# A change to a kernel

A Trainium2 kernel in raw Bass. Each change is traced through the code before it is run; then its result is given, and at the end why.

## The inputs

From the reference program:

~~~python
D_MODEL = 1024
BATCH = 1
SEQ = 1024
DEPTH = 1
DEC_BATCH = 8
DEC_SEQ = 1
PAST_LEN = 4096
PAGE_SIZE = 128
N_GROUPS = 4
W_GRP = D_MODEL // N_GROUPS
HEAD_DIM = 64
H_A = W_GRP // HEAD_DIM
H_C = W_GRP // HEAD_DIM
H_M = 4
HEAD_DIM_M = W_GRP // H_M
G_B = 4
GB_DIM = W_GRP // G_B
CHUNK = 128
QBLK = 128
C_PAIRS = ((128, 1), (512, 4), (2048, 16))
C_WIN = 2048
N_MEM = 256
N_BUCKETS = 32
MAX_DIST = 2048
CONV_W = 3
D_FF = ((8 * D_MODEL // 3 + 127) // 128) * 128
FORGET_BIAS_MEAN = 2.0
EPS = 1e-6
NEG = -1e30
PROJ_WIDTHS = (W_GRP, W_GRP, W_GRP, H_A, W_GRP, W_GRP, W_GRP, W_GRP, W_GRP, W_GRP)
D_IN = sum(PROJ_WIDTHS)
kernel_name = 'hybrid_fox_sgu_dilated_mem_decoder_step'
_drawn_inputs = setup_inputs
def setup_inputs(seed: int = 0) -> dict:
    key = jax.random.key(seed)
    ks = iter(jax.random.split(key, 40))
    def nrm(shape, scale=1.0):
        return scale * jax.random.normal(next(ks), shape, jnp.float32)
    n_pages = PAST_LEN // PAGE_SIZE
    n_used = DEC_BATCH * n_pages
    n_pool = n_used + (n_used + 3) // 4
    cw = min(C_WIN, PAST_LEN)
    page_table = jax.random.permutation(next(ks), n_pool)[:n_used].reshape(DEC_BATCH, n_pages).astype(jnp.int32)
    return {
        'x_prompt': nrm((BATCH, SEQ, D_MODEL)),
        'x_sample': nrm((DEC_BATCH, DEC_SEQ, D_MODEL)),
        'mem_prompt': nrm((BATCH, N_MEM, D_MODEL)),
        'cache_a_k': nrm((DEPTH, n_pool, PAGE_SIZE, H_A, HEAD_DIM)),
        'cache_a_v': nrm((DEPTH, n_pool, PAGE_SIZE, H_A, HEAD_DIM)),
        'cache_a_logf': jax.nn.log_sigmoid(FORGET_BIAS_MEAN + nrm((DEPTH, n_pool, PAGE_SIZE, H_A))),
        'cache_c_k': nrm((DEPTH, DEC_BATCH, cw, H_C, HEAD_DIM)),
        'cache_c_v': nrm((DEPTH, DEC_BATCH, cw, H_C, HEAD_DIM)),
        'cache_mem_k': nrm((DEPTH, DEC_BATCH, N_MEM, H_M, HEAD_DIM_M)),
        'cache_mem_v': nrm((DEPTH, DEC_BATCH, N_MEM, H_M, HEAD_DIM_M)),
        'state_ffn_conv': nrm((DEPTH, DEC_BATCH, CONV_W - 1, 2 * D_FF)),
        'page_table': page_table,
        'norm_mix': 1.0 + nrm((DEPTH, D_MODEL), 0.02),
        'w_in': nrm((DEPTH, D_MODEL, D_IN), D_MODEL ** -0.5),
        'b_forget': FORGET_BIAS_MEAN + nrm((DEPTH, H_A), 0.5),
        'qk_gain': 1.0 + nrm((DEPTH, 6, HEAD_DIM), 0.02),
        'w_spatial': nrm((DEPTH, G_B, CHUNK, CHUNK), CHUNK ** -0.5),
        'b_spatial': 1.0 + nrm((DEPTH, G_B, CHUNK), 0.1),
        'rel_bias': nrm((N_BUCKETS, H_C), 0.1),
        'norm_mem': 1.0 + nrm((DEPTH, D_MODEL), 0.02),
        'w_mem_kv': nrm((DEPTH, D_MODEL, 2 * W_GRP), D_MODEL ** -0.5),
        'norm_out': 1.0 + nrm((DEPTH, D_MODEL), 0.02),
        'w_out': nrm((DEPTH, D_MODEL, D_MODEL), D_MODEL ** -0.5),
        'norm_ffn': 1.0 + nrm((DEPTH, D_MODEL), 0.02),
        'w_up': nrm((DEPTH, D_MODEL, 2 * D_FF), D_MODEL ** -0.5),
        'conv_w': nrm((DEPTH, CONV_W, 2 * D_FF), CONV_W ** -0.5),
        'conv_b': nrm((DEPTH, 2 * D_FF), 0.02),
        'w_down': nrm((DEPTH, D_FF, D_MODEL), D_FF ** -0.5),
    }
def setup_inputs(seed=0):
    import zlib
    import numpy as np
    out = dict(_drawn_inputs(seed))
    spreads = {}
    factors = {'norm_mix': 2.825,
     'norm_mem': 2.837,
     'norm_out': 3.573,
     'norm_ffn': 2.936,
     'conv_b': 5.106}
    for name, (base, spread) in spreads.items():
        noise = np.random.default_rng([zlib.crc32(name.encode()), seed]).standard_normal(out[name].shape)
        drawn = base * np.exp(spread * noise) if base else spread * noise
        out[name] = jnp.asarray(drawn.astype(out[name].dtype))
    for name, factor in factors.items():
        out[name] = (out[name] * factor).astype(out[name].dtype)
    return out
~~~

## The kernel

This version passes the check below. Parts that the changes do not touch are left out, as marked.

~~~python
import math
import numpy as np
import concourse.bass as bass
from concourse import mybir
from concourse.alu_op_type import AluOpType as ALU
from contextlib import ExitStack
P = 128
DM, SEQ, NSAMP, NMEM = 1024, 1024, 8, 256
COLS = NSAMP + SEQ
KC = DM // P
NT = SEQ // P
WG, HD, NH = 256, 64, 4
DFF = 2816
FT = DFF // P
NGRP = FT // 2
PAGES, PSZ, NPOOL = 32, 128, 320
EPS, NEG = 1e-6, -1e30
# ... lines 18 to 20 left out
NR = 2 * SEQ - 1 + P - SEQ
BLK = [(0, 512), (512, 260), (772, 512), (1284, 512), (1796, 512)]
ATT, DIL, MEMG = 0, 1, 2
NSET = 12
# ... lines 25 to 33 left out
def host_constants():
# ... lines 35 to 53 left out
    row = np.where(n > 0, np.log(np.maximum(n, 1)), NEG).astype(np.float32)
# ... lines 55 to 71 left out
def build(nc, t):
# ... lines 73 to 77 left out
    with ctx:
# ... lines 79 to 81 left out
        def at(name, shape, dt=f32, off=None):
            size = int(np.prod(shape[1:])) * 4
            size = (size + 31) // 32 * 32
            o = cur[0] if off is None else off
            if off is None:
                cur[0] += size
            assert o + size <= end, (name, o + size - end)
            return nc.alloc_sbuf_tensor_at(name, list(shape), dt, offset=o), o + size
# ... lines 90 to 112 left out
        qst, o = at("qst", [P, 2, NT, P], f32, hoff); kst, o = at("kst", [P, 2, NT, P], f32, o)
        qst0 = at("qst0", [P, NT, P], f32, u10_0)[0]
        kst0 = at("kst0", [P, NT, P], f32, 224416)[0]
        qhl, o = at("qhl", [P, 2, SEQ], f32r, o); khh, o = at("khh", [P, 2, SEQ], f32r, o)
        q1c, o = at("q1c", [P, 2, SEQ], f32r, o); klc, o = at("klc", [HD + 2, 2, SEQ], f32r, o)
        vring, o = at("vring", [P, 4, 4, WG], f32, o)
        assert o <= cur[0]
        R = cur[0]
# ... lines 121 to 129 left out
        crow, o = at("crow", [4 * NT, 3, P], f32r, o)
# ... lines 131 to 135 left out
        sqt1 = at("sqt1", [P, 516], f32, pidx_end + 4096)[0]
        rtab = at("rtab", [4, NR], f32, 224416)[0]
        relb = at("relb", [32, NH], f32, 224416 + 4608)[0]
# ... lines 139 to 160 stand in the diff
        sA, o = at("sA", [P, 8, PAGES, NH], f32, o)
        accx = at("accx", [NSAMP, 2, NH, HD], f32, o - 4096)[0]
        sacx, sq_end = at("sacx", [P, COLS], f32, o - 4096)
# ... lines 164 to 167 left out
        oS = at("oS", [NSAMP, 4, WG], f32, bias0)[0]
        qb, o = at("qb", [P, 8, WG], f32, o)
        ring, o = at("ring", [P, 4, 4, WG], f32, o)
# ... lines 171 to 193 left out
        ps = ctx.enter_context(nc.psum_tensor("ps", [P, 8, 512], f32))
# ... lines 195 to 202 left out
        ident, ones, ustr = cv("id"), cv("one"), cv("u")
# ... lines 204 to 209 left out
        scr_b = dram("scr_b", (SEQ, WG))
        scr_qs = dram("scr_qs", (3, NSAMP, WG))
        scr_r = dram("scr_r", (8, NR))
# ... lines 213 to 215 left out
        def S(name):
            if name not in sems:
                sems[name] = ctx.enter_context(nc.semaphore(name))
            return sems[name]
        units = [(5, 0), (5, 1)] + [(b, tt) for b in range(5) for tt in ["S"] + list(range(NT))]
        UI = {k: i for i, k in enumerate(units)}
        NU = len(units)
        prompt_no = {}
# ... lines 224 to 227 left out
        WID = [w for _, w in BLK] + [512]
        NORM = {0: (0, 8, 0), 3: (0, 8, 2), 4: (256, 4, 4), 5: (0, 4, 5)}
        COPY = {1: (0, 256), 4: (0, 256), 5: (256, 256)}
        norm_units = [k for k in units if k[0] in NORM]
        NI = {k: i for i, k in enumerate(norm_units)}
        dve_units = [k for k in units if k[0] in NORM or k[0] == 1]
# ... lines 234 to 253 left out
        def dve_last(k):
            return max([DI[m] + 1 for m in dve_units if UI[m] <= UI[k]], default=0)
# ... lines 256 to 268 left out
        n_out = {0: 2, 1: 1, 2: 1, 3: 2, 4: 2, 5: 2}
        NKP = 48
# ... lines 271 to 282 left out
        NKA = NSAMP * PAGES // 4
        kpool = t["cache_a_k"].rearrange("o n p h e -> (o n) p (h e)")
# ... lines 285 to 287 left out
        def load_pages(sp, pool, seq, group, slot, pages=range(4), dst=ring, sem="ring_ld"):
            for j in pages:
                page = sp.value_load(ptab[0:1, bass.ds(seq * PAGES + (group * 4 + j), 1)], min_val=0, max_val=NPOOL - 1)
                sp.dma_start(dst[:, slot, j, :], pool[bass.ds(page, 1)].rearrange("o p c -> p (o c)"))\
                    .then_inc(S(f"{sem}{slot}"), 16)
# ... lines 293 to 303 left out
        def cm_load(sp, dst, i, sem, key):
            g, c, b0 = cm[i]
            if g == DIL:
                src = ck_rows(t["cache_c_" + key], c, b0)
                n = CROWS[c]
            else:
                src = t["cache_mem_" + key][0, b0:b0 + 4, c * P:(c + 1) * P].rearrange("b r h e -> r b (h e)")
                n = P
            sp.dma_start(dst[0:n], src).then_inc(sem, 16)
        HEADS = [(ATT, hh) for hh in range(NH)] + [(MEMG, 0), (MEMG, 2)] + [(DIL, hh) for hh in range(NH)]
        PAIR = [0, 0, 1, 1, 2, 3, 4, 4, 5, 5]
# ... lines 315 to 320 left out
        PREP_AT = {4: "q0", 5: "k0", 6: "q1", 7: "k1"}
        def two(H):
            return HEADS[H][0] != MEMG
        def nblk(g):
            return NT - g % NT if two(g // NT) else 4
        def qtile(g):
            return NT - 1 - g % NT if two(g // NT) else g % NT
# ... lines 328 to 334 stand in the diff
        V0, V1, V2 = 12, 26, 42
        M0, C0 = 4 * NT, 6 * NT
        v_step = [4 + k for k in range(V0)] + [16 + (k - V0) * 16 // (V1 - V0) for k in range(V0, V1)] + \
# ... lines 338 to 364 left out
        def _(sp):
            sp.dma_start(prm_a[:, :], t["prm"][:, 0:PR["gain"][1]]).then_inc(S("prm_ld"), 16)
            def w_load(q):
                b, kc = divmod(q, KC)
                b -= 1
                src = t["w_in"][0, kc * P:(kc + 1) * P, BLK[b][0]:BLK[b][0] + WID[b]] if b >= 0 else \
                    t["w_mem"][0, kc * P:(kc + 1) * P, :]
                if q >= 4:
                    sp.wait_ge(S("w_split"), q - 3)
                sp.dma_start(wst[:, q % 4, 0:WID[b]], src).then_inc(S(f"w_ld{q % 4}"), 16)
# ... lines 375 to 384 left out
            sp.dma_start(scr_r[4:8, :], rtab[:, :]).then_inc(S("rdram"), 16)
            sp.dma_start(scr_r[0:4, :], t["cmask"]).then_inc(S("rdram"), 16)
# ... lines 387 to 390 left out
            def outputs(k):
                b, tt = k
                n = prompt_no[k]
                z = zo[:, n % 4, :]
                r = slice(tt * P, (tt + 1) * P)
                so = S(f"zo_out{n % 4}")
                if b == 2:
                    sp.wait_ge(S("ob_ready"), tt + 1)
                    sp.dma_start(scr_b[r, :], ob[:, tt % 2, :]).then_inc(S(f"ob_out{tt % 2}"), 16)
                    return
                if b in NORM:
                    sp.wait_ge(S("zo_dve"), NI[k] + 1)
                if b in COPY:
                    sp.wait_ge(S("act_z"), UI[k] + 1)
                dst = {0: (scr_q[0], o_ka), 1: (o_va,), 3: (scr_q[1], o_kc), 4: (o_vc, scr_q[2]), 5: (o_mk, o_mv)}[b]
                for i, d in enumerate(dst):
                    sp.dma_start(d[r, :], z[:, i * WG:(i + 1) * WG]).then_inc(so, 16)
            def pair(x, hp):
                return x[:, hp * P:(hp + 1) * P].rearrange("(t p) c -> p t c", p=P)
            def qk_load(hp):
                grp, par = PAIR_GROUP[hp], hp % 2
                nk = 2 if grp == MEMG else NT
# ... lines 413 to 418 stand in the diff
                    w_load(q)
                if k == (0, 5):
# ... lines 421 to 423 left out
                    for s4 in range(4):
                        load_pages(sp, kpool, 0, s4, s4)
                for n in K_AT[u]:
                    if 4 <= n + 3 < NKP:
                        sp.wait_ge(S("k_used"), n)
                        load_pages(sp, kpool, (n + 3) // 8, (n + 3) % 8, (n + 3) % 4, (0, 1))
                if k == (2, 2):
                    for s4 in range(4):
                        uses = [m for m in prompt_no if prompt_no[m] % 4 == s4 and m[0] in (0, 5)]
                        sp.wait_ge(S(f"zo_out{s4}"), 16 * sum(n_out[m[0]] for m in uses))
                    sp.wait_ge(S("lft_pe"), 10)
                    qk_load(0)
                if u >= 2 and units[u - 2][1] != "S":
                    outputs(units[u - 2])
                if k == (0, 4):
                    sp.wait_ge(S("zs_norm"), 1)
                    sp.dma_start(scr_qs[0], zs[:, 0:WG]).then_inc(S("qs_dram"), 16)
# ... lines 441 to 446 stand in the diff
                        for i, part in enumerate(parts):
# ... lines 448 to 454 stand in the diff
                for a in range(2):
# ... lines 456 to 498 stand in the diff
                        load_pages(sp, vpool, k // 8, k % 8, k % 4, (2, 3), vring, "vs_ld")
                if H in (1, 2) and s == 0:
                    sp.wait_ge(S("s_qk"), 8 * H)
                    c_rows(H + 1)
                if s == 0 and H in (3, 4, 5, 7):
                    sp.wait_ge(S("p_tp"), PN[(H, "k1" if two(H) else "q1")] if H != 4 else PN[(3, "k1")])
# ... lines 505 to 508 left out
                if g == 18:
                    sp.wait_ge(S("k_used"), NKA)
                    sp.wait_ge(S("qs_dram"), 48)
                    sp.dma_start(qb[:, :, :], bass.AP(scr_qs.tensor, scr_qs[1].offset, [[0, P], [1, 8 * WG]])).then_inc(S("qb_ld"), 16)
                if g - 1 in CMK_AT and NKA + 3 + CMK_AT[g - 1] < NKA + NCM:
                    k_load(NKA + 3 + CMK_AT[g - 1])
                if g == 36:
                    sp.wait_ge(S("k_used"), NKA + 6)
                    sp.dma_start(qb[:, :, :], bass.AP(scr_qs.tensor, scr_qs[2].offset, [[0, P], [1, 8 * WG]])).then_inc(S("qb_ld"), 16)
# ... lines 518 to 526 left out
            sp.wait_ge(S("acc_cp"), NSET)
            for q in range(4):
                sp.dma_start(scr_o[q], mkd[32 * q:32 * q + NH, :, :]).then_inc(S("acc_st"), 16)
            sp.wait_ge(S("k_used"), NKA + NCM)
# ... lines 531 to 540 left out
            sp.wait_ge(S("oS"), 4)
# ... lines 542 to 555 left out
            def f_piece(i, src):
                sp.dma_start(fst[:, i % 2], src).then_inc(S(f"f_ld{i % 2}"), 16)
# ... lines 558 to 587 left out
            def wait(self, name, c):
                c += self.base.get(name, 0)
                if c <= self.cur[name]:
                    return
                self.eng.reg_add(self.reg[name], self.reg[name], c - self.cur[name])
                self.cur[name] = c
                self.eng.wait_ge(S("const_ld"), 80)
                self.eng.wait_ge(S(name), self.reg[name])
# ... lines 596 to 601 left out
        class PassTargets:
            def __init__(self, eng):
                self.eng, self.cur = eng, {}
            def wait(self, name, c):
                if c > self.cur.get(name, 0):
                    self.cur[name] = c
                    self.eng.wait_ge(S(name), c)
        def zview(k):
            return ps[0:rows(k), bank[k], :]
        def wait_zo_free(e, k):
            n = prompt_no[k]
            if n >= 4:
                m = [x for x in prompt_no if prompt_no[x] == n - 4][0]
                if m[0] == 2:
                    e.wait_ge(S("ob_ready"), m[1] + 1)
                done = sum(n_out[x[0]] for x in prompt_no if prompt_no[x] % 4 == n % 4 and prompt_no[x] < n and x[0] != 2)
                if done:
                    e.wait_ge(S(f"zo_out{n % 4}"), 16 * done)
# ... lines 620 to 632 left out
        def _(pe):
# ... lines 634 to 655 left out
            def page_transposes():
                pe.wait_ge(S("lfp_ld"), 32)
                for i in range(2):
                    for h in range(NH):
                        pe.transpose(ps[:, 4 + i, h * P:(h + 1) * P], lfp[:, i, h::NH], ident).then_inc(S("lft_pe"), 1)
# ... lines 661 to 667 left out
            def sgu(tt):
# ... lines 669 to 672 left out
                pe.wait_ge(S("act_z"), UI[k] + 1)
                if tt >= 2:
                    pe.wait_ge(S("ob_ready"), tt - 1)
                v = zo[:, prompt_no[k] % 4, WG:2 * WG]
                for g in range(NH):
# ... lines 678 to 686 stand in the diff
                        pe.wait_ge(S("dve_z"), dve_last(pk))
                elif bank[k] in (2, 3):
                    pe.wait_ge(S("rtab"), 4)
                c0 = 0 if tt == "S" else (516 + tt * P if b == 5 else NSAMP + tt * P)
                for kc in range(KC):
                    if tt == "S" or (b == 5 and tt == 0):
                        pe.wait_ge(S("w_split"), POS[b] * KC + kc + 1)
# ... lines 694 to 706 left out
                    elif kc == KC - 1:
                        i.then_inc(S("z_done"), 1)
                if tt == NT - 1 or (b == 5 and tt == 1):
                    pe.wait_ge(S("w_used"), (POS[b] + 1) * KC)
                    pe.sem_inc(S("z_done"), 1)
# ... lines 712 to 724 left out
                if k == (2, 1):
                    pe.wait_ge(S("forget"), 4)
                    pe.transpose(ps[0:32, 7, 64:64 + P], fb[:, 0:32], ident).then_inc(S("csum_pe"), 1)
                if b == 2 and tt not in ("S", 0, 1):
                    sgu(tt - 2)
                if k == (3, "S"):
# ... lines 731 to 762 stand in the diff
                    K2 = HD + 2 if HEADS[H][0] == ATT else HD
                    q0 = qtile(g) * P
                    for c in range(0, W, 512):
                        w = min(512, W - c)
                        out = ps[:, bank_ + c // 512, 0:w]
                        pe.matmul(out, qhl[:, p, q0:q0 + P], khh[:, p, c:c + w], start=True, stop=False)
                        i = pe.matmul(out, q1c[0:K2, p, q0:q0 + P], klc[0:K2, p, c:c + w], start=False, stop=True)
                else:
                    q_ = qhl if s < 4 else q1c
                    for a in range(2):
                        q0, c = a * 512 + (s % 4) * P, a * NMEM
# ... lines 774 to 777 left out
            def tp(g):
                nb = nblk(g)
# ... lines 780 to 784 left out
                if nb > 4:
                    T_.wait("s_evb", big_to[g])
                    for j in range(4, nb):
                        i = pe.transpose(ps[:, 5, (j - 4) * P:(j - 3) * P], lg[:, g % 2, j * P:(j + 1) * P], ident)
                    i.then_inc(S("s_tpb"), 1)
            def pv_(g):
# ... lines 791 to 796 stand in the diff
                for j in range(nb):
                    if two(H):
                        i = pe.matmul(ps[:, 6, 0:HD + 1], pts[:, g % 2, j, :], vst[:, hp % 2, j, H % 2, :],
                                      start=(j == 0), stop=(j == nb - 1))
                    else:
                        a, m = divmod(j, 2)
                        i = pe.matmul(ps[:, 6, a * (HD + 1):(a + 1) * (HD + 1)], pts[:, g % 2, j, :], vst[:, hp % 2, m, a, :],
                                      start=(m == 0), stop=(m == 1))
# ... lines 805 to 810 stand in the diff
                if first:
                    T_.wait("acc_cp", n)
                for q in range(4):
                    if k < NVA:
                        e_, v = sA[:, k // 8, 4 * (k % 8) + q, :], vring[:, k % 4, q, :]
                    else:
                        grp, c, b0 = cm[k - NVA]
                        nk = CROWS[c] if grp == DIL else P
# ... lines 819 to 832 stand in the diff
                H, s = divmod(g, NT)
                piece = PREP_AT.get(s) if H + 1 < len(HEADS) else None
                if piece and (piece != "k1" or two(H + 1)):
                    slot_free(g)
                    prep(H + 1, piece)
# ... lines 838 to 841 left out
                if g == STEPS - 6:
                    T_.wait("acc_cp", NSET)
# ... lines 844 to 851 left out
            def turn(x):
# ... lines 853 to 859 left out
                for j in range(KC):
                    src = oS[:, j // 2, (j % 2) * P:(j % 2 + 1) * P] if tt == "S" else oN[:, tt, j * P:(j + 1) * P]
# ... lines 862 to 960 left out
        def _(act):
# ... lines 962 to 973 left out
            def x_square(i):
                c, w, kc, _ = xwhere(i)
                if kc == 0:
                    if i == 2 * KC:
                        act.wait_ge(S("st_pe"), 1)
                    act.activation(sacx[:, c], xslot(i), ACT.Square).then_inc(S("x_sq"), 1)
                else:
                    if i >= 3:
                        act.wait_ge(S("x_acc"), i - 1)
                    act.activation((sqt0 if i % 2 else sqt1)[:, 0:w], xslot(i), ACT.Square).then_inc(S("x_sq"), 1)
# ... lines 984 to 996 left out
            act.wait_ge(S("dve_set"), 1)
# ... lines 998 to 1007 left out
            def bias_copies():
                act.wait_ge(S("rdram"), 32)
# ... lines 1010 to 1015 left out
            for u, k in enumerate(units):
# ... lines 1017 to 1024 left out
                act.wait_ge(S("rs_row"), 1 if b == 5 else 2 if u < UI[(0, 3)] else 3)
                act.wait_ge(S("z_done"), u + 1)
                dst = zdst(k)
                if b in COPY or b == 2:
                    if tt != "S":
                        wait_zo_free(act, k)
                    elif b == 1:
                        act.wait_ge(S("zs_norm"), 1)
# ... lines 1033 to 1044 left out
                m.then_inc(S("act_z"), 1)
                if k == (0, 3):
                    bias_copies()
                for n in K_AT[u]:
                    if 4 <= n + 3 < NKP:
                        act.wait_ge(S("k_used"), n)
                        load_pages(act, kpool, (n + 3) // 8, (n + 3) % 8, (n + 3) % 4, (2, 3))
                if k == (1, NT - 1):
                    act.wait_ge(S("forget"), 1)
                    act.activation(fb[:, :], fb[:, :], ACT.Exp).then_inc(S("fb_act"), 1)
                    act.wait_ge(S("fb_act"), 1)
                    act.activation(fb[:, :], fb[:, :], ACT.Ln, bias=1.0).then_inc(S("fb_act"), 1)
                if k == (2, 2):
# ... lines 1058 to 1064 stand in the diff
                T_.wait("p_tp", PN[(H, piece)])
                i, p = int(piece[1]), H % 2
                if not two(H):
                    for a in range(2):
                        r0 = a * HD
                        if piece[0] == "q":
                            m = act.activation((q1c if i else qhl)[0:HD, p, a * 512:(a + 1) * 512], ps[r0:r0 + HD, 1, 0:512], ACT.Copy)
                        else:
                            c, z = slice(a * NMEM, (a + 1) * NMEM), ps[r0:r0 + HD, 3, 0:NMEM]
                            act.activation(khh[HD:P, p, c], z, ACT.Copy)
                            m = act.activation(khh[0:HD, p, c], z, ACT.Copy)
                    m.then_inc(S("p_hi"), 1)
# ... lines 1077 to 1087 stand in the diff
            def ex(g):
                W = P * nblk(g)
                T_.wait("s_nm", g + 1)
                if not two(g // NT):
                    T_.wait("s_tpa", g - 1)
                if two(g // NT):
# ... lines 1094 to 1099 left out
            def eva(g):
                nb = min(4, nblk(g))
                T_.wait("s_tpa", g + 1)
                T_.wait("s_pv", g - 1)
                act.activation(pts[:, g % 2, 0:nb, :].rearrange("p b c -> p (b c)"), ps[:, 4, 0:nb * P],
# ... lines 1105 to 1110 stand in the diff
                v = sA[:, 4 * half:4 * half + 4].rearrange("p b g h -> p (b g h)")
                act.activation(v, v, ACT.Exp).then_inc(S("e_act"), 1)
            def samp_exp_cm():
                for g, s_ in ((1, sC), (2, sM)):
                    T_.wait("sub", 2 + g)
                    v = s_[:, :, :, :].rearrange("p c b h -> p (c b h)")
                    act.activation(v, v, ACT.Exp).then_inc(S("e_act"), 1)
                T_.wait("en_sub", 2)
                for g in range(2):
                    act.activation(small[0:8, g, 136:140], small[0:8, g, 136:140], ACT.Exp).then_inc(S("en_act"), 1)
            sq_no = [0]
            def o_square(x, tt):
                T_.wait("o_sq", sq_no[0])
                act.activation(osqj[:, :], oN[:, tt, x * WG:(x + 1) * WG], ACT.Square,
                               accum_out=sso[:, 8 * SX[x] + tt:8 * SX[x] + tt + 1]).then_inc(S("o_sq"), 1)
                sq_no[0] += 1
            def value_pages(g):
                for n in V_PAIR.get(g, ()):
                    if n < V0:
# ... lines 1130 to 1140 stand in the diff
                if 0 <= g - 2 < STEPS:
                    eva(g - 2)
                H, s = divmod(g, NT)
                piece = PREP_AT.get(s) if H + 1 < len(HEADS) else None
                if piece and (piece != "k1" or two(H + 1)):
                    hi(H + 1, piece)
# ... lines 1147 to 1156 left out
                if 40 <= g < 56:
                    T_.wait("ob_ld", 16)
                    T_.wait("dve_set", 7)
# ... lines 1160 to 1176 left out
            act.wait_ge(S("acc_st"), 64)
            act.wait_ge(S("s_pv"), STEPS)
            w_out_hi(0)
# ... lines 1180 to 1186 stand in the diff
            w_out_hi(1)
            for x in range(2, 9):
                turn_hi(x)
            def up_hi(i, src):
                half, q4 = i // 2, i % 2
                act.activation(uhi[:, half, 4 * q4:4 * q4 + 4, :].rearrange("p k c -> p (k c)"), src, ACT.Copy)\
                    .then_inc(S("f_hi"), 1)
            def square_x2(d):
# ... lines 1195 to 1197 left out
                act.activation(sqx[:, :], x2[:, DORD[d], :], ACT.Square).then_inc(S("sqx"), 1)
# ... lines 1199 to 1214 left out
            act.activation(c3(rstd_bc[:, :]), U3(1), ACT.Sqrt, scale=1.0 / DM, bias=epsc[:, 0:1]).then_inc(S("ms_cp"), 1)
# ... lines 1216 to 1272 left out
        def _(dve):
# ... lines 1274 to 1278 left out
            dve.memset(ssx[:, :], 1.0).then_inc(S("dve_set"), 1)
            dve.memset(fa[:, :], 0.0).then_inc(S("dve_set"), 1)
            dve.memset(epsc[:, :], EPS).then_inc(S("dve_set"), 1)
# ... lines 1282 to 1354 left out
            def finish_norm(k):
                c0, nh, g0 = NORM[k[0]]
                r, i = rows(k), NI[k]
                dst = zdst(k)[:, c0:c0 + nh * HD]
# ... lines 1359 to 1377 left out
                    dve.sem_inc(S("zs_norm"), 1)
# ... lines 1379 to 1450 left out
            def forget_bias(half):
                T_.wait("k_used", 32 * (half + 1))
# ... lines 1453 to 1461 left out
            for u, k in enumerate(units):
# ... lines 1463 to 1467 left out
                def granule(n):
                    def kw():
                        dve.wait_ge(S("qb_ld"), 16)
                        dve.wait_ge(S(f"ring_ld{n % 4}"), k_total(n))
# ... lines 1472 to 1495 left out
                if k == (1, NT - 1):
                    dve.wait_ge(S("dve_z"), DI[k] + 1)
# ... lines 1498 to 1506 left out
                if k == (2, 1):
                    dve.wait_ge(S("csum_pe"), 1)
                    dve.tensor_copy(fb[:, 0:32], ps[:, 7, 0:32]).then_inc(S("forget"), 1)
                if k == (2, 3):
                    dve.wait_ge(S("crow"), 2)
                    dve.tensor_tensor(crow[:, 1, :], ps[0:32, 7, 64:64 + P], crow[:, 0, :].bitcast(f32), ALU.subtract)\
                        .then_inc(S("crow"), 1)
# ... lines 1514 to 1524 left out
            def lo(H, piece):
                T_.wait("p_hi", PN[(H, piece)])
                i, p = int(piece[1]), H % 2
                if not two(H):
                    for a in range(2):
                        r0 = a * HD
                        if piece[0] == "q":
                            q_, c = q1c if i else qhl, slice(a * 512, (a + 1) * 512)
                            m = dve.tensor_tensor(q_[HD:P, p, c], ps[r0:r0 + HD, 1, 0:512], q_[0:HD, p, c].bitcast(f32), ALU.subtract)
                        else:
                            c = slice(a * NMEM, (a + 1) * NMEM)
                            m = dve.tensor_tensor(klc[0:HD, p, c], ps[r0:r0 + HD, 3, 0:NMEM], khh[0:HD, p, c].bitcast(f32),
                                                  ALU.subtract)
                    m.then_inc(S("p_lo"), 1)
# ... lines 1539 to 1556 stand in the diff
            dve.memset(sC[:, :, :, :], NEG)
            dve.wait_ge(S("ob_out0"), 64)
            dve.wait_ge(S("ob_out1"), 64)
            dve.wait_ge(S("crow_dram"), 64)
            def score(g):
                H, s = divmod(g, NT)
                grp, hh = HEADS[H]
                W = P * nblk(g)
                T_.wait("s_qk", g + 1)
                if two(H):
                    if grp == ATT:
                        T_.wait("toeA_ld", 16)
# ... lines 1569 to 1582 left out
            def evb(g):
                nb = nblk(g)
                if nb > 4:
                    T_.wait("s_tpb", big_to[g + 1])
                    T_.wait("s_pv", g - 1)
                    dve.tensor_copy(pts[:, g % 2, 4:nb, :].rearrange("p b c -> p (b c)"),
                                    ps[:, 5, 0:(nb - 4) * P]).then_inc(S("s_evb"), 1)
# ... lines 1590 to 1604 left out
            def cm_dot(i):
# ... lines 1606 to 1609 left out
                T_.wait(f"ring_ld{i % 4}", k_total(NKA + i))
                link(dve.tensor_tensor(kv, kv, qb[0:nk, b0:b0 + 4, :], ALU.mult))
                dst = (sC if grp == DIL else sM)[0:nk, c, b0:b0 + 4, :]
                dve.tensor_reduce(out=dst, in_=kv.rearrange("p b (h e) -> p (b h) e", e=HD), axis=AX.X, op=ALU.add)\
                    .then_inc(S("k_used"), 1)
            def dil_bias():
                T_.wait("k_used", NKA + 6)
# ... lines 1617 to 1644 left out
            def sample_gate():
                link(dve.tensor_tensor(by_head(prod8[:, 1, :]), by_head(v_), bc(pv("w00", 8)), ALU.mult))
                link(dve.tensor_tensor(by_head(prod8[:, 1, :]), by_head(prod8[:, 1, :]), bc(pv("b0", 8)), ALU.add))
                dve.tensor_tensor(oS[:, 2, :], prod8[:, 1, :], u_, ALU.mult).then_inc(S("oS"), 1)
                dve.wait_ge(S("oS"), 1)
            def sample_out(g):
# ... lines 1651 to 1660 left out
                if g < 2:
# ... lines 1662 to 1665 left out
                    dve.tensor_tensor(by_head(oS[:, pos, :]), by_head(prod8[:, 0, :]), bc(rd), ALU.mult)\
                        .then_inc(S("oS"), 1)
                    dve.wait_ge(S("oS"), g + 2)
                else:
                    link(dve.reciprocal(rd, den))
                    dve.tensor_tensor(by_head(oS[:, pos, :]), by_head(acc), bc(rd), ALU.mult).then_inc(S("oS"), 1)
# ... lines 1672 to 1675 left out
            for g in range(STEPS + 3):
# ... lines 1677 to 1681 left out
                piece = PREP_AT.get(s) if H + 1 < len(HEADS) else None
                if piece and (piece != "k1" or two(H + 1)):
                    lo(H + 1, piece)
                if g >= 3:
# ... lines 1686 to 1697 stand in the diff
                    subtract_a(1)
                    new_weight(0)
                if g in CMK_AT:
# ... lines 1701 to 1705 left out
                if g == 45:
                    T_.wait("k_used", NKA + NCM)
# ... lines 1708 to 1737 left out
            dve.wait_ge(S("oS"), 4)
# ... lines 1739 to 1869 left out
        def _(pool):
# ... lines 1871 to 1879 left out
            def inverse_rms(out, src, width, done, value):
                r = src.shape[0]
                n = src.shape[1]
                pool.tensor_scalar(out, src, 1.0 / width, EPS, ALU.mult, ALU.add).then_inc(S("pool_chain"), 1)
# ... lines 1884 to 1904 left out
            for u, k in enumerate(units):
                if k == (0, "S"):
                    pool.wait_ge(S("st_cp"), 2)
                    inverse_rms(rsx[:, 0:4], ssx[:, 0:4], DM, "rs_row", 2)
                    for i in range(2 * KC, 3 * KC):
                        x_add(i)
# ... lines 1911 to 1916 stand in the diff
                    if i >= 2:
                        pool.wait_ge(S("zo_dve"), i - 1)
                    inverse_rms(rsn[0:r, i % 2, 0:nh], ssn[0:r, i % 2, 0:nh], HD, "rs_norm", i + 1)
            def v_load(k):
                if k >= 4:
                    pool.wait_ge(S("v_used"), k - 3)
                if k < NVA:
# ... lines 1924 to 1936 stand in the diff
                if k == 43:
                    max_all(4, 2, 0, 32)
# ... lines 1939 to 1941 left out
                v_load(k)
# ... lines 1943 to 1948 left out
def kernel(x_prompt, x_sample, mem_prompt, cache_a_k, cache_a_v, cache_a_logf, cache_c_k, cache_c_v,
# ... lines 1950 to 1993 left out
    zs, lf, u = r["o_zs"], r["o_lf"], r["o_u10"].transpose(2, 1, 0).reshape(18, 2 * DFF)
# ... lines 1995 to 2004 left out
~~~

## The check

Each version is built for the chip and then run in the instruction-level simulator with its race detector on. The run must end, and the outputs must be finite and agree with the reference within bounds. A version can fail by a data race, a semaphore race, a deadlock, NaN or inf, wrong values, a read of memory that it has not written, or a refusal by the build. The simulator fills memory that was never written with NaN and refuses most reads of bytes that still belong to an earlier tile.

## Change 1, to the kernel above

~~~diff
--- before.py
+++ after.py
@@ -139,22 +139,22 @@
         o2 = R
         oN, o2 = at("oN", [P, NT, DM], f32, o2)
         att0 = o2
-        mkd, o2 = at("mkd", [P, NSET, WG], f32, o2)
         vst, o2 = at("vst", [P, 2, NT, 2, HD + 1], f32, o2)
-        toe0 = o2
-        toeA, o2 = at("toeA", [P, SEQ], f32, o2)
         toeC, o2 = at("toeC", [P, 2, SEQ], f32, o2)
-        lg0 = o2
-        lg, o2 = at("lg", [P, 2, SEQ], f32, o2)
-        pts0 = o2
-        pts, o2 = at("pts", [P, 2, NT, P], f32, o2)
         nm, o2 = at("nm", [P, 2, 3], f32, o2)
         rc, o2 = at("rc", [P, 2, 2], f32, o2)
         sC, o2 = at("sC", [P, 3, 8, NH], f32, o2); sM, o2 = at("sM", [P, 2, 8, NH], f32, o2)
         small, o2 = at("small", [P, 3, 32 * 5], f32, o2)
         sso, o2 = at("sso", [P, 36], f32, o2); rso, o2 = at("rso", [P, 36], f32, o2)
         osqj, o2 = at("osqj", [P, WG], f32, o2)
-        osq = at("osq", [P, 2, DM], f32, lg0)[0]
+        toe0 = o2
+        assert o2 == R + 24576 * 2 + 2 * 2048
+        toeA, o2 = at("toeA", [P, SEQ], f32, o2)
+        mkd, o2 = at("mkd", [P, NSET, WG], f32, o2)
+        lg0 = o2
+        lg, o2 = at("lg", [P, 2, SEQ], f32, o2)
+        pts, o2 = at("pts", [P, 2, NT, P], f32, o2)
+        osq = at("osq", [P, DM], f32, lg0)[0]
         acc8 = at("acc8", [NSAMP, NH, NH, HD], f32, toe0)[0]
         o = max(o, o2)
         zs, o = at("zs", [NSAMP, 2308], f32, o)
@@ -328,7 +328,8 @@
         big_to = [0]
         for g_ in range(STEPS):
             big_to.append(big_to[-1] + (nblk(g_) > 4))
-        prep_list = [(H, p) for H in range(len(HEADS)) for p in ("q0", "k0", "q1", "k1") if p != "k1" or two(H)]
+        FIRST = {"k0": 4, "k1": 5, "q1": 6, "q0": 7}
+        prep_list = [(H, p) for H in range(len(HEADS)) for p in (("q0", "k0", "q1", "k1") if H else FIRST) if p != "k1" or two(H)]
         PN = {k: i + 1 for i, k in enumerate(prep_list)}
         NVA = NSAMP * PAGES // 4
         NV = NVA + NCM
@@ -413,6 +414,16 @@
                 qd, kd = (qst0, kst0) if hp == 0 else (qst[:, par], kst[:, par])
                 sp.dma_start(qd[:, :, :], pair(scr_q[grp], hp % 2)).then_inc(S(f"qk_ld{par}"), 16)
                 sp.dma_start(kd[:, 0:nk, :], pair((o_ka, o_kc, o_mk)[grp], hp % 2)).then_inc(S(f"qk_ld{par}"), 16)
+            def toe_load(dst, row, sem):
+                r = row + 3 if row else 0
+                src = scr_r[r:r + 1, 0:SEQ]
+                sp.dma_start(dst, bass.AP(src.tensor, src.offset, [[1, P], [1, SEQ]])).then_inc(S(sem), 16)
+            def k_load(n):
+                sp.wait_ge(S("k_used"), n - 3)
+                if n < NKA:
+                    load_pages(sp, kpool, n // 8, n % 8, n % 4)
+                else:
+                    cm_load(sp, ring[:, n % 4], n - NKA, S(f"ring_ld{n % 4}"), "k")
             for u, k in enumerate(units):
                 b, tt = k
                 for q in CT_load[u]:
@@ -441,6 +452,12 @@
                     sp.wait_ge(S("qs_dram"), 16)
                     sp.dma_start(qb[:, :, :], bass.AP(scr_qs.tensor, scr_qs[0].offset, [[0, P], [1, 8 * WG]]))\
                         .then_inc(S("qb_ld"), 16)
+                if k == (4, 1):
+                    sp.wait_ge(S("w_split"), 6 * KC)
+                    sp.wait_ge(S("rdram"), 32)
+                    toe_load(toeA[:, :], 0, "toeA_ld")
+                if k in ((4, 6), (4, 7)):
+                    k_load(NKP + k[1] - 6)
                 if k == (3, 0):
                     sp.wait_ge(S("crow"), 3)
                     for half, parts in ((0, (0, 1)), (1, (2, 2))):
@@ -448,7 +465,6 @@
                             sp.dma_start(scr_c[4 * half:4 * half + 4, i].rearrange("h (t p) -> h t p", p=P), crow[:, part, :].bitcast(f32))\
                                 .then_inc(S("crow_dram"), 16)
                     sp.dma_start(t["o_lf"], lf[:, :]).then_inc(S("out"), 16)
-            outputs(units[NU - 2])
             def v_load(hp):
                 grp, par = PAIR_GROUP[hp], hp % 2
                 nk = 2 if grp == MEMG else NT
@@ -456,43 +472,30 @@
                     c = (hp % 2) * P + a * HD
                     src = (o_va, o_vc, o_mv)[grp][:, c:c + HD].rearrange("(t p) e -> p t e", p=P)
                     sp.dma_start(vst[:, par, 0:nk, a, 0:HD], src).then_inc(S(f"v_ld{par}"), 16)
-            def toe_load(dst, row, sem):
-                r = row + 3 if row else 0
-                src = scr_r[r:r + 1, 0:SEQ]
-                sp.dma_start(dst, bass.AP(src.tensor, src.offset, [[1, P], [1, SEQ]])).then_inc(S(sem), 16)
             def c_rows(H):
                 sp.dma_start(klc[HD:HD + 2, H % 2, :].bitcast(f32), scr_c[H]).then_inc(S(f"c_ld{H % 2}"), 16)
-            def k_load(n):
-                sp.wait_ge(S("k_used"), n - 3)
-                if n < NKA:
-                    load_pages(sp, kpool, n // 8, n % 8, n % 4)
-                else:
-                    cm_load(sp, ring[:, n % 4], n - NKA, S(f"ring_ld{n % 4}"), "k")
-            for n in range(NKP, NKP + 3):
-                k_load(n)
+            k_load(NKP + 2)
             sp.wait_ge(S("z_done"), NU)
             sp.wait_ge(S("crow_dram"), 64)
             c_rows(0)
             v_load(0)
-            sp.wait_ge(S("rdram"), 32)
-            sp.wait_ge(S("zo_out0"), 16 * sum(n_out[m[0]] for m in prompt_no if prompt_no[m] % 4 == 0 and m[0] != 2))
-            toe_load(toeA[:, :], 0, "toeA_ld")
+            outputs(units[NU - 2])
+            outputs(units[NU - 1])
             c_rows(1)
-            outputs(units[NU - 1])
-            qk_load(1)
-            v_load(1)
-            sp.dma_start(oN[:, :, 2 * WG:3 * WG], scr_b.rearrange("(t p) c -> p t c", p=P)).then_inc(S("ob_ld"), 16)
-            sp.wait_ge(S("zs_norm"), 3)
-            sp.dma_start(scr_qs[1], zs[:, BLK[3][0]:BLK[3][0] + WG]).then_inc(S("qs_dram"), 16)
-            sp.dma_start(scr_qs[2], zs[:, BLK[4][0] + WG:BLK[4][0] + 2 * WG]).then_inc(S("qs_dram"), 16)
-            sp.dma_start(t["o_zs"], zs[:, :]).then_inc(S("out"), 16)
-            for s4 in range(4):
-                uses = [k for k in prompt_no if prompt_no[k] % 4 == s4]
-                sp.wait_ge(S(f"zo_out{s4}"), 16 * sum(0 if k[0] == 2 else n_out[k[0]] for k in uses))
             for g in range(STEPS):
                 H, s = divmod(g, NT)
                 if g < 16:
                     k_load(NKP + 3 + g)
+                if g == 1:
+                    qk_load(1)
+                if g == 3:
+                    sp.wait_ge(S("zs_norm"), 3)
+                    sp.dma_start(scr_qs[1], zs[:, BLK[3][0]:BLK[3][0] + WG]).then_inc(S("qs_dram"), 16)
+                    sp.dma_start(scr_qs[2], zs[:, BLK[4][0] + WG:BLK[4][0] + 2 * WG]).then_inc(S("qs_dram"), 16)
+                    sp.dma_start(t["o_zs"], zs[:, :]).then_inc(S("out"), 16)
+                    v_load(1)
+                if g == 8:
+                    sp.dma_start(oN[:, :, 2 * WG:3 * WG], scr_b.rearrange("(t p) c -> p t c", p=P)).then_inc(S("ob_ld"), 16)
                 for k in V_PAIR.get(g, ()):
                     if k >= V0:
                         sp.wait_ge(S("v_used"), k - 3)
@@ -678,9 +681,32 @@
                     i = pe.matmul(ps[:, 4 + tt % 2, g * HD:(g + 1) * HD], wsT[:, g, :], v[:, g * HD:(g + 1) * HD],
                                   start=True, stop=True)
                 i.then_inc(S("sgu_pe"), 1)
+            T_ = PassTargets(pe)
+            def prep(H, piece):
+                hp, i = PAIR[H], int(piece[1])
+                src, bank_ = (qst, 1) if piece[0] == "q" else (kst, 3)
+                src = src[:, hp % 2]
+                if hp == 0:
+                    src = qst0 if piece[0] == "q" else kst0
+                if H == 0:
+                    bank_ = FIRST[piece]
+                T_.wait(f"qk_ld{hp % 2}", 32 * (hp // 2 + 1))
+                if i == 1 and H > 0:
+                    T_.wait("p_lo", PN[(H, piece[0] + "0")])
+                nb = 2 if piece == "k0" and not two(H) else 4
+                for j in range(nb):
+                    m = pe.transpose(ps[:, bank_, j * P:(j + 1) * P], src[:, 4 * i + j, :], ident)
+                m.then_inc(S("p_tp"), 1)
             for u, k in enumerate(units):
                 b, tt = k
                 pk = prev_in_bank(k)
+                if k == units[NU - 1]:
+                    pe.wait_ge(S("ob_ready"), NT)
+                    pe.wait_ge(S("crow"), 3)
+                    pe.wait_ge(S("act_z"), UI[(4, "S")] + 1)
+                    pe.wait_ge(S("dve_z"), dve_last((4, "S")))
+                    for piece in FIRST:
+                        prep(0, piece)
                 if pk is not None:
                     pe.wait_ge(S("act_z"), UI[pk] + 1)
                     if dve_last(pk):
@@ -731,32 +757,19 @@
                     sgu(6)
                 if k == (3, 0):
                     sgu(7)
-            T_ = PassTargets(pe)
-            def prep(H, piece):
-                hp, i = PAIR[H], int(piece[1])
-                src, bank_ = (qst, 1) if piece[0] == "q" else (kst, 3)
-                src = src[:, hp % 2]
-                if hp == 0:
-                    src = qst0 if piece[0] == "q" else kst0
-                if H == 0:
-                    bank_ = 4 if piece[0] == "q" else 5
-                T_.wait(f"qk_ld{hp % 2}", 32 * (hp // 2 + 1))
-                if i == 1:
-                    T_.wait("p_lo", PN[(H, piece[0] + "0")])
-                nb = 2 if piece == "k0" and not two(H) else 4
-                for j in range(nb):
-                    m = pe.transpose(ps[:, bank_, j * P:(j + 1) * P], src[:, 4 * i + j, :], ident)
-                m.then_inc(S("p_tp"), 1)
             def slot_free(g):
                 if g >= 2:
                     T_.wait("s_nm" if two((g - 2) // NT) else "s_exp", g - 1)
             def qk(g):
                 H, s = divmod(g, NT)
                 W = P * nblk(g)
+                if g == NT // 2:
+                    T_.wait("p_lo", PN[(0, "q0")])
                 if s == 0:
-                    T_.wait("p_lo", PN[(H, "k1" if two(H) else "q1")])
+                    T_.wait("p_lo", PN[(H, "k1" if two(H) and H else "q1")])
                     if HEADS[H][0] == ATT:
                         T_.wait(f"c_ld{H % 2}", 16 * (H // 2 + 1))
+                        T_.wait("q_ones", H % 2 + 1)
                 slot_free(g)
                 p, bank_ = H % 2, 2 * (g % 2)
                 if two(H):
@@ -791,6 +804,7 @@
                 H, s = divmod(g, NT)
                 hp, nb = PAIR[H], nblk(g)
                 T_.wait(f"v_ld{hp % 2}", 32 * (hp // 2 + 1))
+                T_.wait("dve_set", 7)
                 T_.wait("s_eva", g + 1)
                 T_.wait("s_evb", big_to[g + 1])
                 T_.wait("s_o", g)
@@ -805,6 +819,7 @@
                 i.then_inc(S("s_pv"), 1)
             def v_sum(k):
                 n, first, final = vset(k)
+                T_.wait("dve_set", 7)
                 T_.wait(f"vr_ld{k % 4}", v_total(k))
                 T_.wait(f"vs_ld{k % 4}", v_total_sp(k))
                 T_.wait("e_act", 1 if k < 32 else 2 if k < NVA else 3 if n < 10 else 4)
@@ -819,14 +834,9 @@
                         e_, v = (sC if grp == DIL else sM)[0:nk, c, b0 + q, :], vring[0:nk, k % 4, q, :]
                     m = pe.matmul(ps[32 * q:32 * q + NH, 7, 0:WG], e_, v, start=first, stop=final)
                 m.then_inc(S("v_used"), 1)
-            pe.wait_ge(S("ob_ready"), NT)
-            for s in (4, 5, 6, 7):
-                prep(0, PREP_AT[s])
-            pe.wait_ge(S("zo_dve"), len(norm_units))
+            pe.wait_ge(S("dve_z"), len(dve_units))
             pe.wait_ge(S("act_z"), NU)
             pe.wait_ge(S("q_ones"), 1)
-            pe.wait_ge(S("dve_set"), 7)
-            pe.wait_ge(S("p_lo"), 4)
             for g in range(STEPS + 3):
                 if 0 <= g - 2 < STEPS:
                     tp(g - 2)
@@ -1058,7 +1068,6 @@
                     act.wait_ge(S("csum_pe"), 2)
                     act.activation(crow[:, 0, :], ps[0:32, 7, 64:64 + P], ACT.Copy).then_inc(S("crow"), 1)
                     act.activation(crow[:, 2, :], ones[0:32, :], ACT.Copy, scale=0.0).then_inc(S("crow"), 1)
-            act.activation(fb[:, 0:1], fb[:, 0:1], ACT.Exp)
             act.wait_ge(S("z_done"), NU)
             T_ = PassTargets(act)
             def hi(H, piece):
@@ -1077,11 +1086,11 @@
                     return
                 c, r0 = slice(i * 512, i * 512 + 512), p * HD
                 if piece[0] == "q":
-                    z = ps[r0:r0 + HD, 4 if H == 0 else 1, 0:512]
+                    z = ps[r0:r0 + HD, 1 if H else FIRST[piece], 0:512]
                     act.activation(qhl[0:HD, p, c], z, ACT.Copy)
                     m = act.activation(q1c[0:HD, p, c], z, ACT.Copy)
                 else:
-                    z = ps[r0:r0 + HD, 5 if H == 0 else 3, 0:512]
+                    z = ps[r0:r0 + HD, 3 if H else FIRST[piece], 0:512]
                     act.activation(khh[HD:P, p, c], z, ACT.Copy)
                     m = act.activation(khh[0:HD, p, c], z, ACT.Copy)
                 m.then_inc(S("p_hi"), 1)
@@ -1105,6 +1114,8 @@
                                ACT.Copy).then_inc(S("s_eva"), 1)
             def set_copy(n, k):
                 T_.wait("v_used", k + 1)
+                for s4 in range(4):
+                    T_.wait(f"zo_out{s4}", 16 * sum(n_out[m[0]] for m in prompt_no if prompt_no[m] % 4 == s4 and m[0] != 2))
                 act.activation(mkd[:, n, :], ps[:, 7, 0:WG], ACT.Copy).then_inc(S("acc_cp"), 1)
             def samp_exp(half):
                 T_.wait("sub", half + 1)
@@ -1130,11 +1141,10 @@
                         if n >= 4:
                             T_.wait("v_used", n - 3)
                         load_pages(act, vpool, n // 8, n % 8, n % 4, (2, 3), vring, "vs_ld")
-            hi(0, "q0")
-            hi(0, "k0")
+            for piece in FIRST:
+                hi(0, piece)
+            act.activation(fb[:, 0:1], fb[:, 0:1], ACT.Exp)
             value_pages(0)
-            hi(0, "q1")
-            hi(0, "k1")
             for g in range(STEPS + 4):
                 for n, k in SET_END.get(g - 1, ()):
                     set_copy(n, k)
@@ -1180,7 +1190,7 @@
             act.wait_ge(S("oS"), 4)
             for g in range(4):
                 act.wait_ge(S("o_sq"), 32 + g)
-                act.activation(osq[0:8, 1, g * WG:(g + 1) * WG], oS[:, g, :], ACT.Square,
+                act.activation(osq[0:8, g * WG:(g + 1) * WG], oS[:, g, :], ACT.Square,
                                accum_out=sso[0:8, 32 + g:33 + g]).then_inc(S("o_sq"), 1)
             turn_hi(0)
             turn_hi(1)
@@ -1539,18 +1549,18 @@
                     return
                 c, r0 = slice(i * 512, i * 512 + 512), p * HD
                 if piece[0] == "q":
-                    m = dve.tensor_tensor(qhl[HD:P, p, c], ps[r0:r0 + HD, 4 if H == 0 else 1, 0:512], qhl[0:HD, p, c].bitcast(f32),
+                    m = dve.tensor_tensor(qhl[HD:P, p, c], ps[r0:r0 + HD, 1 if H else FIRST[piece], 0:512], qhl[0:HD, p, c].bitcast(f32),
                                           ALU.subtract)
                 else:
-                    m = dve.tensor_tensor(klc[0:HD, p, c], ps[r0:r0 + HD, 5 if H == 0 else 3, 0:512], khh[0:HD, p, c].bitcast(f32),
+                    m = dve.tensor_tensor(klc[0:HD, p, c], ps[r0:r0 + HD, 3 if H else FIRST[piece], 0:512], khh[0:HD, p, c].bitcast(f32),
                                           ALU.subtract)
                 m.then_inc(S("p_lo"), 1)
             dve.wait_ge(S("z_done"), NU)
-            lo(0, "q0")
             lo(0, "k0")
+            lo(0, "k1")
             finish_norm(pending)
             lo(0, "q1")
-            lo(0, "k1")
+            lo(0, "q0")
             dve.memset(vst[:, :, :, :, HD:HD + 1].rearrange("p a t h e -> p (a t h) e"), 1.0).then_inc(S("dve_set"), 1)
             dve.memset(ps[:, 7, 0:WG], 0.0).then_inc(S("dve_set"), 1)
             dve.memset(sso[:, :], 1.0)
@@ -1686,12 +1696,12 @@
                     out(g - 3)
                 if g == 1:
                     subtract_a(0)
-                if g < 16:
-                    n = NKP + g
+                if 1 <= g <= 16:
+                    n = NKP + g - 1
                     def kw(n=n):
                         T_.wait(f"ring_ld{n % 4}", k_total(n))
                     k_dot(n, n // 8, n % 8, n % 4, qb[:, n // 8:n // 8 + 1, :], kw, lambda: T_.wait("k_mul", n + 1))
-                if g == 16:
+                if g == 17:
                     forget_bias(1)
                     maxima(0, 4, 8)
                 if g == 19:
@@ -1911,6 +1921,11 @@
                 if k == (0, 3):
                     pool.wait_ge(S("st_cp"), 3)
                     inverse_rms(rsx[:, 4:9], ssx[:, 4:9], DM, "rs_row", 3)
+                if k == units[NU - 1]:
+                    pool.wait_ge(S("rs_norm"), len(norm_units) - 1)
+                    pool.wait_ge(S("z_done"), NU)
+                    pool.memset(q1c[HD:HD + 2, 0, :].bitcast(f32), 1.0).then_inc(S("q_ones"), 1)
+                    pool.wait_ge(S("q_ones"), 1)
                 if k in NI:
                     i, r, nh = NI[k], rows(k), NORM[k[0]][1]
                     pool.wait_ge(S("ss_dve"), i + 1)
@@ -1924,13 +1939,13 @@
                     load_pages(pool, vpool, k // 8, k % 8, k % 4, (0, 1), vring, "vr_ld")
                 else:
                     cm_load(pool, vring[:, k % 4], k - NVA, S(f"vr_ld{k % 4}"), "v")
-            pool.wait_ge(S("z_done"), NU)
             pool.wait_ge(S("rs_norm"), len(norm_units))
-            pool.memset(q1c[HD:HD + 2, :, :].bitcast(f32), 1.0).then_inc(S("q_ones"), 1)
             pool.wait_ge(S("q_ones"), 1)
+            pool.memset(q1c[HD:HD + 2, 1, :].bitcast(f32), 1.0).then_inc(S("q_ones"), 1)
+            pool.wait_ge(S("q_ones"), 2)
             max_all(1, 0, 0, 16)
             for k in range(NV):
-                if k == 17:
+                if k == 18:
                     max_all(2, 0, 16, 32)
                 if k == 35:
                     max_all(3, 1, 0, 32)
~~~

### Trace

**Step 1. The diff in order.**
- Layout: `vst`, `toeC` and the small tiles come first, then `toeA`, `mkd`, `lg`, `pts`. `pts0` goes and `osq` shrinks to `[P, DM]`.
- `FIRST`: head 0 prep order and banks become k0:4, k1:5, q1:6, q0:7.
- SP: `toe_load` moves to unit (4,1), `k_load(48)` and `k_load(49)` to (4,6) and (4,7). `qk_load(1)`, `v_load(1)`, the `zs` stores and the `ob_ld` load move into the g loop. The `zo_out` waits after the unit loop leave SP.
- PE: head 0 prep moves before the last unit. There are new `p_lo`, `q_ones` and `dve_set` waits, and `dve_z` replaces `zo_dve`.
- ACT: `set_copy` waits `zo_out`, the `hi` order changes, and the dummy `fb` Exp moves after it.
- DVE: `lo` order changes, and page dots move one step later.
- Pool: the ones memset is split, and `max_all(2...)` moves to k 18.

**Step 2. Does the new layout assert hold?** `oN` is 32768 bytes; `vst` is 2·8·2·65·4 = 8320, giving 41088; `toeC` 8192 gives 49280. `nm` and `rc` take 32 each: 49344. `sC` 384 and `sM` 256: 49984. `small` 1920: 51904. `sso` and `rso` take 160 each: 52224. `osqj` 1024: 53248. The assert wants 49152 + 4096 = 53248, so it holds. The same tiles are summed as before, so the end does not grow.

**Step 3. What lies under `toeA` at (4,1)?** `toeA` takes 4096 bytes and `mkd` 12288, so `lg0 = toe0 + 16384`. The widest `WID` is 512, so a four-slot `wst` and a four-slot `zo` would be 8192 bytes each. SP waits `w_split` at 6·KC = 48, every split of six blocks, before `toeA`; that frees `wst`. `rdram` 32 orders both writes of `scr_r`. The `wst` and `zo` allocation lines are left out, so their placement is consistent with the assert but not printed.

**Step 4. `mkd` over `zo`.** The only writer of `mkd` is `set_copy`, which now waits all four `zo_out` totals, `b == 2` excluded as in `outputs`. SP issues `outputs(units[NU - 2])` and `outputs(units[NU - 1])` before its g loop, so the totals are reachable. The last needs `zo_dve`, from `finish_norm(pending)`, which sits after two `lo` calls needing only ACT. No cycle arises.

**Step 5. Who orders DRAM reads once SP drops these `zo_out` waits?** `qk_load(1)` reads `scr_q[0]` and `o_ka`, covered by SP's wait at (2,2). `v_load(1)` reads `o_va`, whose `zo` slots were reused by blocks 3 and 4 after `wait_zo_free`; `z_done` NU carries that. The next pair reads `scr_q[2]`, written by unit (4,7). SP reaches H = 3 after `p_tp` of (3, k1), transposed at g = 23. Set 0 ends at k = 7, `v_step` 11, so ACT has passed `zo_out` near g = 12, and PE at 23 depends on later ACT work. That orders it.

**Step 6. Head 0 counts.** `PN` gives k0 1, k1 2, q1 3, q0 4. PE, ACT and DVE all follow that order. `qk(0)` waits `p_lo` 3. `qtile` gives tiles 7 to 4 for g 0 to 3, all in q1. At g = 4 the tile is 3, in q0, and `if g == NT // 2` waits `p_lo` 4. Head 1 uses the old order q0, k0, q1, k1, matching `PREP_AT`.

**Step 7. Are banks 4 to 7 free before the last unit?** Banks 4 and 5 held `sgu` output; `ob_ready` NT closes them. Bank 7 fed `crow`; ACT increments twice and DVE once, and `crow` 3 waits for all. Bank 6 is covered by `act_z` and `dve_last` of (4, "S"), though the `bank` table is left out. Afterwards `tp(0)` reuses 4 and 5 behind `qk(0)`'s `p_lo` 3. `pv_` on bank 6 and `v_sum` on bank 7 wait `dve_set` 7, whose memset follows `lo(0, "q0")` on DVE. DVE waited `p_hi` there, so ACT's reads are over too. PE writing scores in banks 0 to 3 waits `act_z` NU and all of `dve_z`, the count used for bank reuse.

**Step 8. `q_ones`.** Pool waits `z_done` NU, fills rows 64 and 65 of half 0, and increments to 1; the other half gives 2. `qk` waits `H % 2 + 1`: 1 for head 0, 2 for head 1. ACT writes rows 0 to 63 only, so no bytes meet. Pool's new `z_done` wait does not block DVE, which waits for `z_done` before its last `finish_norm`.

**Step 9. The page stream.** `k_load(48)` at (4,6) waits `k_used` 45; `k_load(49)` waits 46. Granules below 48 belong to the unit loop, and SP has already issued its `K_AT` loads and `outputs((4,5))`, so a DVE in unit (4,7) needs nothing more from SP. In the g loop DVE does n = 47 + g: g = 1 gives 48, g = 16 gives 63. SP at g waits `k_used` 48 + g, met by DVE step g; at g = 15 it waits 63. `forget_bias(1)` at 17 waits 64. Pool's `max_all` at k = 18 follows `v_load(17)`, which needs `v_used` 14; granule 13 has `v_step` 16 + 16 // 14 = 17, before DVE's step 19. No deadlock.

**Step 10. The `zs` stores at g = 3.** They wait `zs_norm` 3, and `qb` is reloaded only after `qs_dram` 48 at g = 18. `ob_ld` at g = 8 is first needed at g = 40.

**Step 11. Moved dummy Exp on `fb`.** It now runs after the four `hi` calls. Does another engine write those bytes meanwhile? If `fb` lay under `lg`, `score(0)` could meet it, since PE does not wait for ACT past `p_lo` 3. The address of `fb` is left out; no printed line puts it there.

**Step 12. Later aliases.** `osq` is now written as `[0:8, ...]` in the 4096-byte tile, after `oS` 4. The users of `att0` and `toe0` in the output stage are left out. `acc8` needs 4096 bytes and still fits over `toeA`. `vst` + `toeC` is 16512 bytes and `toeA` + `mkd` is 16384, so blocks of 16384 would fit both places; `act.wait_ge(S("acc_st"), 64)` still guards `mkd`.

**Step 13. Weighing.** No printed line yields a certain fault. The riskiest new access is `mkd` and `toeA` over `zo` and `wst` while stores fly; `set_copy`'s `zo_out` waits and `w_split` 6·KC close it. Remaining doubt sits in unseen aliases, with a data race the likeliest failure. The forecast is a pass.

Verdict before the run: it passes the check (chance of passing: 71 in 100).

### Result

The version failed with a data race.

~~~text
RaceCondition: Single-core race (core 0)
WRITE(ps) without proper synchronization with prior op READ(ps) which is DVE instruction #349, but this WRITE is only synchronized with DVE instructions through #346.
Prior Instruction I-14106 : DVE TensorTensor wait:S[p_hi]>=4 out=[dt.float32r@qhl_74_set+131072:[[2048, 64], [1, 512]]] in=[dt.float32@ps_set+3584:[[4096, 64], [1, 512]], dt.float32@qhl_74_set:[[2048, 64], [1, 512]]] op=AluOpType.subtract  update:S[p_lo]++1
Current Instruction I-14108 : DVE Memset out=[dt.float32@ps_set+3584:[[4096, 128], [1, 256]]] mode=Const constant=0  update:S[dve_set]++1
~~~

## Trying a fix

The message names two DVE instructions. The prior one, waiting `p_hi` 4, is `lo(0, "q0")`: it reads `ps` at 3584 = 7·512, bank 7, partitions 0 to 63. The current one is `dve.memset(ps[:, 7, 0:WG], 0.0)`, synchronized only through #346 while the read is #349. The change set this off with `FIRST`, whose `"q0": 7` moves that piece from bank 4 into the bank that is cleared. `p_hi` 4 covers ACT's reads, but program order on DVE does not cover DVE's own read. A repair can let the memset wait for the fourth `p_lo`. Placing the wait directly before it keeps the banks and piece order. Among the other printed reuses, banks 4 and 5 stand behind `p_lo` 3, and banks 6 and 7 on PE behind `dve_set` 7.

~~~diff
--- before.py
+++ after.py
@@ -1563,4 +1563,5 @@
             lo(0, "q0")
             dve.memset(vst[:, :, :, :, HD:HD + 1].rearrange("p a t h e -> p (a t h) e"), 1.0).then_inc(S("dve_set"), 1)
+            dve.wait_ge(S("p_lo"), 4)
             dve.memset(ps[:, 7, 0:WG], 0.0).then_inc(S("dve_set"), 1)
             dve.memset(sso[:, :], 1.0)
~~~

All four `lo` calls of head 0 precede the wait and raise `p_lo` to exactly 4; head 1 adds to it only later on the same engine. The wait is therefore reachable and orders the bank 7 read before the clear. No count or allocation changes. The remaining risk is a second fault behind this one: the moved `fb` Exp, `toeA` or `mkd` over tiles whose placement is left out, or the shifted page dots. A pass is likelier than not. Chance of passing: 72 in 100.

The patched version passed the check.

The run confirms that the pair on bank 7 is ordered now and that no second fault shows in the simulator; the patched version was not run on a chip. The patch cures the fault and keeps every part of the change. In the checker's view it gives up the freedom of this memset to start before `lo(0, "q0")` has completed. The wait could also stand before the `vst` memset, which would order that one too.

## Why change 1 failed

The deciding rule comes from the message: the checker does not take queue order alone on DVE as completion of an earlier read by a DVE compute instruction. Such a write on DVE needs an explicit drain or a wait that can pass only after the read has completed, for example on the semaphore that the read raises, or on one raised by work that is itself ordered after the read.

Before the change the same memset was safe because head 0's `lo` calls read banks 4 and 5, which it does not touch.

On a chip, harm is not expected (not run). `lo(0, "q0")` writes from partition 64, quadrant 2, and the `vst` memset writes from partition 0. The skill page's model holds such an instruction until all earlier Vector instructions have finished. The bank 7 memset follows it in a strict FIFO.

The trace in hindsight. Step 7 went wrong. It reached the exact pair and closed it with "whose memset follows `lo(0, "q0")` on DVE". That covers PE's later use of bank 7 and ACT's earlier read, but assumes that DVE's own read needs nothing beyond queue order. Waits such as `dve.wait_ge(S("oS"), 1)`, which follows the DVE instruction that raises `oS`, show the kernel ordering DVE after itself elsewhere; the patched version does the same here.

Step 1 listed `FIRST` with q0 in bank 7 but did not list the unchanged memset of that bank as a neighbour.

Step 13 named a data race as the likeliest failure but placed it in unseen aliases, so that guess does not count as finding it. Its sentence "No printed line yields a certain fault" is false, because the `FIRST` line, `lo(0, "q0")` and the bank 7 memset were all printed. The byte sum of step 2, the `PN` counts of step 6 and the `v_step` value of step 9 recount correctly.

To carry over. When a change moves a tile's data to another PSUM bank, list every unchanged instruction that reads or writes that bank, and for a writer on the reader's own engine look for an explicit drain between the two, or a wait on the reader's semaphore or on one whose increment is ordered after the read. This checker does not accept queue order there.
